# A change to a kernel

A Trainium2 kernel in raw Bass. Each change is traced through the code before it is run; then its result is given, and at the end why.

## The inputs

From the reference program:

~~~python
D_MODEL = 1024
BATCH = 1
SEQ = 512
DEPTH = 2
HEAD_DIM = 64
MOBA_HEADS = 8
MOBA_BLOCK = 256
MOBA_TOPK = 3
MOBA_QCHUNK = 16
DIFF_HEADS = 4
DIFF_HEAD_DIM = 64
DIL_HEADS = 8
DIL_CONFIGS = ((128, 1), (512, 4), (2048, 16))
DIL_BLOCK = 128
MLA_HEADS = 4
MLA_Q_RANK = 256
MLA_KV_RANK = 128
MLA_NOPE_DIM = 128
MLA_ROPE_DIM = 64
MLA_V_DIM = 128
ROPE_THETA = 10000.0
Q_BLOCK = 128
REL_BUCKETS = 32
REL_MAX_DIST = 1024
N_BIAS_HEADS = MOBA_HEADS + DIFF_HEADS + DIL_HEADS
D_FF = 2816
CONV_WIDTH = 3
EPS = 1e-6
NEG = -1e30
N_EVEN = (DEPTH + 1) // 2
N_ODD = DEPTH // 2
MOBA_W = MOBA_HEADS * HEAD_DIM
DIFF_QK_W = DIFF_HEADS * 2 * DIFF_HEAD_DIM
DIFF_V_W = DIFF_HEADS * 2 * DIFF_HEAD_DIM
EVEN_IN_SPLIT = (MOBA_W, MOBA_W, MOBA_W, DIFF_QK_W, DIFF_QK_W, DIFF_V_W)
EVEN_IN = sum(EVEN_IN_SPLIT)
EVEN_MIX = MOBA_W + DIFF_V_W
DIL_W = DIL_HEADS * HEAD_DIM
ODD_IN_SPLIT = (DIL_W, DIL_W, DIL_W, MLA_Q_RANK, MLA_KV_RANK, MLA_ROPE_DIM)
ODD_IN = sum(ODD_IN_SPLIT)
def setup_inputs(seed=0):
    out = dict(first_inputs(seed))
    for name, value in second_inputs(seed + 1).items():
        if name != "x":
            out[name + "_2"] = value
    return out
def setup_inputs(seed=0):
    import zlib
    import numpy as np
    out = dict(_drawn_inputs(seed))
    spreads = {}
    factors = {'diff_lambda': 4.474,
     'diff_subln': 2.765,
     'odd_norm1': 7.144,
     'mla_q_norm': 8.0,
     'mla_kv_norm': 8.0,
     'ffn_conv_b': 3.023,
     'qk_norm_q_2': 7.352,
     'qk_norm_k_2': 6.979,
     'conv_b_2': 4.908}
    for name, (base, spread) in spreads.items():
        noise = np.random.default_rng([zlib.crc32(name.encode()), seed]).standard_normal(out[name].shape)
        drawn = base * np.exp(spread * noise) if base else spread * noise
        out[name] = __import__('jax').numpy.asarray(drawn.astype(out[name].dtype))
    for name, factor in factors.items():
        out[name] = (out[name] * factor).astype(out[name].dtype)
    return out
~~~

## The kernel

This version passes the check below. Parts that the changes do not touch are left out, as marked.

~~~python
from contextlib import ExitStack
import math
import numpy as np
import concourse.bass as bass
from concourse import mybir
F = mybir.dt.float32
FR = mybir.dt.float32r
ALU = mybir.AluOpType
ACT = mybir.ActivationFunctionType
S = 512
P = 128
DT = 8
FT = 22
QT = S // P
EPS = 1e-6
BIG = 1e30
STRIP = 14 * 64
LAYERS2 = 2
SEGMENTS = {
    "moba_q0": (2, 1024), "moba_v": (4, 1024), "moba_qk": (6, 1024),
    "diff_q0": (2, 1024), "diff_v": (4, 1024), "diff_qk": (6, 1024),
    "out0": (8, 1024), "up0": (44, 1024), "down0": (16, 1536),
    "mla_cq": (2, 1024), "dil_v": (4, 1024), "mla_kv": (2, 1024), "dil_q0": (2, 1024), "dil_qk": (6, 1024),
    "mla_head": (4, 768),
    "out1": (8, 1024), "up1": (44, 1024), "down1": (16, 1536),
    "axial_kv": (2, 1024), "pool": (6, 1024), "axial_q": (6, 512), "na_q0": (2, 1024),
    "na_v": (4, 1024), "na_qk": (6, 1024), "merge": (24, 1536), "out2": (8, 1024), "up2": (44, 1024), "down2": (16, 1536),
}
COLS1 = [("even_norm1", 8), ("ffn_norm0", 8), ("odd_norm1", 8), ("ffn_norm1", 8), ("final", 8),
         ("q_norm", 2), ("kv_norm", 1), ("subln", 1), ("conv0", 4 * FT), ("conv1", 4 * FT)]
COLS2 = [("mix_pre", 8), ("mix_post", 8), ("ffn_pre", 8), ("ffn_post", 8), ("b_gate", 24),
         ("gain_q", 1), ("gain_k", 1), ("pool_scale", 4), ("conv2", 8 * FT)]
def column_starts():
    at, n = {}, 0
    for name, k in COLS1 + COLS2:
        at[name] = n
        n += k
    per_layer = sum(k for _, k in COLS2)
    return at, per_layer, n + per_layer * (LAYERS2 - 1) + DT
CAT, CPER, NCOLS = column_starts()
STRIP_PARTS = {"causal": 4, "diff": 4, "na": 2}
def counts(kind, seg=None, fin=0, mix=0):
    c = dict(e=SEGMENTS[seg][0] if seg else 0, a=0, b=0, u=0, g=0, v=0, n=fin, f=0, k=0, s=0, q=0, h=0, x=0, z=0,
             m=0, d=0, r=0, xs=0, st=0, df=0, pl=0, dr=0, dc=0)
    if kind == "x_in":
        c.update(s=1 + DT, q=DT, h=DT)
    elif kind == "v":
        c.update(v=1, f=fin)
    elif kind == "q0":
        c.update(a=1, b=1)
    elif kind in ("causal", "na", "diff"):
        c.update(a=3, b=3, u=32, g=4, st=2 * STRIP_PARTS[kind], d=4 * UNIT_LINKS[kind], df=4 if kind == "diff" else 0,
                 dr=0 if kind == "diff" else 16, dc=0 if kind == "diff" else 4)
    elif kind == "axial":
        c.update(a=3, b=2 + 3, u=32, g=4, d=TURN_LINKS + UNIT_LINKS[kind], r=4, dr=16, dc=4)
    elif kind == "mla":
        c.update(a=8, b=8, u=16, g=4, d=4 * UNIT_LINKS[kind])
    elif kind == "mla_cq":
        c.update(a=1, b=1, f=fin)
    elif kind == "mla_kv":
        c.update(a=1, b=1, d=2)
    elif kind == "norm_small":
        c.update(d=1)
    elif kind == "norm_post":
        c.update(q=DT, h=DT, x=DT, d=DT)
    elif kind == "norm_final":
        c.update(q=DT, h=DT, x=DT)
    elif kind == "out":
        c.update(a=4, b=4, s=DT if mix else 1 + DT, q=DT, h=0 if mix else DT, xs=0 if mix else DT)
    elif kind == "up1":
        c.update(a=FT, b=FT, z=FT, k=1, d=1 + FT * 2)
    elif kind == "up2":
        c.update(a=FT, b=FT, z=FT, k=1, d=1 + FT * 5)
    elif kind == "merge":
        c.update(a=24, b=24, m=8, d=4 * 2)
    elif kind == "axial_kv":
        c.update(b=3, v=1, k=1, d=2 + TURN_LINKS, r=1)
    elif kind == "pool":
        c.update(a=5, pl=4, d=(1 + 2 + 3 + 4) + 4 * 2)
    c["w"] = 1 if kind == "v" else 0
    return c
UNIT_LINKS = {"causal": 0, "na": 2, "diff": 8 + 4 + 1 + 3, "axial": 3 * 3, "mla": 4 + 1}
TURN_LINKS = 2
SUM_STEP = 4
FILL = {"moba": [3, 3, 2, 2, 3, 3, 0, 0], "axial": [3, 3, 2, 0, 0, 0, 0, 0]}
# ... lines 86 to 94 stand in the diff
    ("diff_q0", counts("q0", "diff_q0")), ("diff_v", counts("v", "diff_v")), ("diff", counts("diff", "diff_qk")),
    ("out0", counts("out", "out0")),
    ("up0", counts("up1", "up0")), ("down0", counts("out", "down0")),
    ("mla_cq", counts("mla_cq", "mla_cq", fin=1)), ("norm_cq", counts("norm_small")), ("dil_v", counts("v", "dil_v")),
    ("mla_kv", counts("mla_kv", "mla_kv")), ("norm_ckv", counts("norm_small")), ("dil_q0", counts("q0", "dil_q0")),
    ("dil", counts("causal", "dil_qk")),
    ("mla", counts("mla", "mla_head")),
    ("out1", counts("out", "out1")),
    ("up1", counts("up1", "up1")), ("down1", counts("out", "down1", mix=1)),
    ("norm_final", counts("norm_final", fin=1)),
]
PHASES2 = [
    ("axial_kv", counts("axial_kv", "axial_kv")), ("pool", counts("pool", "pool")),
    ("axial", counts("axial", "axial_q")),
    ("na_q0", counts("q0", "na_q0")), ("na_v", counts("v", "na_v")), ("na", counts("na", "na_qk")),
    ("merge", counts("merge", "merge")), ("out2", counts("out", "out2", mix=1)),
    ("norm_mp", counts("norm_post", fin=1)),
    ("up2", counts("up2", "up2")), ("down2", counts("out", "down2", mix=1)),
    ("norm_fp", counts("norm_post", fin=1)),
]
KEYS = list(PHASES1[0][1])
def starts():
    at, now = {}, {k: 0 for k in KEYS}
    for name, c in PHASES1 + PHASES2:
        at[name] = dict(now)
        now = {k: now[k] + c[k] for k in KEYS}
    per = {k: sum(c[k] for _, c in PHASES2) for k in KEYS}
    return at, per
START, PER = starts()
def here(name, layer=None):
    if layer is None:
        return START[name]
    return {"l": layer, **{k: START[name][k] + layer * PER[k] if PER[k] else START[name][k] for k in KEYS}}
def axial_turn(b, n):
    return {**b, "e": b["e"] + 2 * (n - 1), "a": b["a"] + n - 1, "b": b["b"] + 2 + n - 1, "r": b["r"] + n, "turn": n}
def tile(t, j):
    if isinstance(j, int):
        return t[:, j, :]
    return t[:, bass.ds(j, 1), :].rearrange("p a n -> p (a n)")
def build(nc, x_in, weights, consts, cols_in, lam_in, rel_in, rpb_in, strips_rel, strips_na, out):
    with ExitStack() as ctx:
        def sb(name, shape, dt=F, stack=None):
            return (stack or ctx).enter_context(nc.sbuf_tensor(name, shape, dt))
        def sem(name):
            return ctx.enter_context(nc.semaphore(name))
        x = sb("x", [P, DT, S])
        hl = sb("hl", [P, DT, S], FR)
        region = ExitStack()
        mix = sb("mix", [P, DT, S], F, region)
        region.close()
        hh = sb("hh", [P, DT, S], FR)
        region = ExitStack()
        acth = sb("acth", [P, FT, S], FR, region)
        actl = sb("actl", [P, FT, S], FR, region)
        region.close()
        region = ExitStack()
        yh = sb("yh", [P, 12, S], FR, region)
        yl = sb("yl", [P, 12, S], FR, region)
        inner = ExitStack()
        mh = sb("mh", [P, DT, S], FR, inner)
        ml = sb("ml", [P, DT, S], FR, inner)
        inner.close()
        inner = ExitStack()
        V = sb("V", [P, QT, S], F, inner)
        q_sb = sb("q_sb", [P, S], F, inner)
        k_sb = sb("k_sb", [P, S], F, inner)
        qr_sb = sb("qr_sb", [P, S], F, inner)
        kr_sb = sb("kr_sb", [P, S], F, inner)
        biased = [sb(f"biased{i}", [P, S], F, inner) for i in range(2)]
        probs = [sb(f"probs{i}", [P, S], F, inner) for i in range(2)]
        probsT = [sb(f"probsT{i}", [P, S], F, inner) for i in range(2)]
        y_tok = [sb(f"y_tok{i}", [P, QT, P], F, inner) for i in range(2)]
        strip = [sb(f"strip{i}", [P, STRIP], F, inner) for i in range(2)]
        inner.close()
        region.close()
        region = ExitStack()
        squares = sb("squares", [P, DT, S], F, region)
        region.close()
        fence = sb("fence", [P, 2 * FT * S])
        raw = [sb(f"raw{i}", [P, 1536]) for i in range(2)]
# ... lines 175 to 214 left out
        PA, PB, S0, S1, T0, T1, O0, O1 = (
            ctx.enter_context(nc.psum_tensor(n, [P, S], F))
            for n in ("PA", "PB", "S0", "S1", "T0", "T1", "O0", "O1"))
        SB, TB, OB = (S0, S1), (T0, T1), (O0, O1)
        GATE, VALUE, GELU, PROD = S0, S1, T0, T1
        den_ready, den_copied = sem("den_ready"), sem("den_copied")
# ... lines 221 to 226 left out
        pa_taken, pb_taken = sem("pa_taken"), sem("pb_taken")
# ... lines 228 to 245 left out
        ax_sq, ax_ss, ax_n, ax_rot, ax_done = (sem(n) for n in ("ax_sq", "ax_ss", "ax_n", "ax_rot", "ax_done"))
# ... lines 247 to 260 left out
        def _(sp):
# ... lines 262 to 335 left out
            with sp.Fori(0, LAYERS2) as layer:
                entries("axial_kv", here("axial_kv", layer), layer)
                entries("pool", here("pool", layer), layer)
                entries("axial_q", here("axial", layer), layer)
# ... lines 340 to 371 left out
        def _(pe):
# ... lines 373 to 508 left out
                    if j == DT:
                        pe.wait_ge(*bank_free)
                    qk_part(b, j, j + 1)
                return [lambda j=j: part(j) for j in range(2 * DT)]
            def attention(b, b0, kind, last_parts=(), last_plan=()):
                u = b["u"]
                full = kind in ("na", "axial")
                values = (lambda g, c, k: axial_v[:, k * P + c:k * P + c + 64]) if kind == "axial" else (
                    lambda g, c, k: V[:, k, g * P + c:g * P + c + 64])
                turns = Y_TURN[kind]
                end = turns[3]
                if kind == "axial":
                    parts = sum((q_parts(axial_turn(b, n)) for n in (1, 2, 3)), []) + list(last_parts)
                else:
                    parts = sum((qk_parts({**b, **{n: b[n] + m * g for n, m in (("e", 2), ("a", 1), ("b", 1))}},
                                          *((y_split, 2 * (b["g"] + max(g - 1, 0)) + 1) if kind == "diff" else
                                            (den_copied, b["dc"] + max(g - 1, 0))))
                                 for g in range(3)), []) + list(last_parts)
                slots = FILL[kind] * 3 + list(last_plan)
                slots += [0] * (end + 1 - len(slots))
                assert sum(slots) == len(parts)
                def span(t):
                    return S if full else (t // 2 % 4 + 1) * P
                def score(t):
                    g, head, qt = t // 8, t % 2, t // 2 % 4
                    if kind == "axial":
                        if t % 8 == 0:
                            pe.wait_ge(ax_done, b["r"] + g + 1)
                    elif t == 0:
                        pe.wait_ge(pa_taken, b0["a"] + 2)
                        pe.wait_ge(pb_taken, b0["b"] + 2)
                    elif t % 8 == 0:
                        pe.wait_ge(pa_taken, b["a"] + g + 1)
                        pe.wait_ge(pb_taken, b["b"] + g + 1)
                    if t < 2:
                        pe.wait_ge(v_copied, 4 * b["v"] - 3 + t)
                    pe.wait_ge(s_taken, u + t + 1)
                    r = slice(64 * head, 64 * head + 64)
                    mm(SB[head][:, 0:span(t)], queries[g % 2][r, qt * P:qt * P + P],
                       (axial_key if kind == "axial" else keys[g % 2])[r, 0:span(t)],
                       start=True, stop=True).then_inc(s_ready, 1)
                for t in range(end + 1):
                    if t < 32 and t % 2 == 0:
                        score(t); score(t + 1)
                    if t in turns:
                        (y_turn if kind == "diff" else den_turn)(b, turns.index(t), kind)
                    if kind == "axial" and t < 24 and t % 8 == TURN["sum"]:
                        q_turn(axial_turn(b, t // 8 + 1))
                    for part in parts[sum(slots[:t]):sum(slots[:t + 1])]:
                        part()
                    tt = t - 2
                    if 0 <= tt < 32:
                        if tt < 2:
                            pe.wait_ge(v_copied, 4 * b["v"] - 1 + tt)
                        pe.wait_ge(p_ready, u + tt + 3)
                        pe.wait_ge(pt_copied, u + tt + 1)
                        transposed(tt, span(tt)).then_inc(pt_ready, 1)
                    tv = t - 3
                    if 0 <= tv < 32:
                        if tv == 0:
                            pe.wait_ge(y_split, 2 * b["g"] + 1)
                        g, head = tv // 8, tv % 2
                        if kind == "diff":
                            pe.wait_ge(pt_copied, u + tv + 3)
                            pe.wait_ge(o_taken, u + tv + 1)
                            weighted(tv, span(tv), P, lambda k: V[:, k, g * P:g * P + P]).then_inc(o_ready, 1)
                        elif head:
                            if tv % 8 == 1:
                                pe.wait_ge(o_taken, u + 8 * max(g - 1, 0) + 2)
                            pe.wait_ge(pt_copied, u + tv + 3)
                            weighted_pair(OB[g % 2], tv // 2 % 4, span(tv), lambda head, k: values(g, 64 * head, k))
            def weighted_pair(bank, qt, L, values):
                q = slice(qt * P, qt * P + P)
                for k in range(L // P):
                    for head in range(2):
                        r = slice(64 * head, 64 * head + 64)
                        last = mm(bank[r, q], values(head, k), probsT[head][:, k * P:k * P + P], start=(k == 0),
                                  stop=(k == L // P - 1))
                        if k == L // P - 1:
                            last.then_inc(o_ready, 1)
            def den_turn(b, g, kind):
                pe.wait_ge(den_ready, b["dr"] + 4 * g + 4)
                if g < 3 and kind == "axial":
                    pe.wait_ge(pb_taken, b["b"] + 2 + min(g + 1, 3) + 1)
                elif g < 3:
                    pe.wait_ge(pb_taken, b["b"] + min(g + 2, 3) + 1)
                else:
                    pe.wait_ge(o_taken, b["u"] + 24 + 2)
                for qt in range(QT):
                    for head in range(2):
                        r = rden_of[g % 2][:, 2 * qt + head:2 * qt + head + 1].to_broadcast([P, 64])
                        last = mm((PB if g < 3 else O0)[64 * head:64 * head + 64, qt * P:qt * P + P], r, ident[:, :],
                                  start=True, stop=True)
                last.then_inc(yt_ready, 2)
            def y_turn(b, g, kind):
                pe.wait_ge(y_normed, b["df"] + g + 1)
                if g < 3:
                    pe.wait_ge(pb_taken, b["b"] + min(g + 2, 3) + 1)
                for qt in range(QT):
                    last = nc.tensor.transpose((PB if g < 3 else O0)[:, qt * P:qt * P + P], y_tok[g % 2][:, qt, :],
                                               ident[:, :])
                last.then_inc(yt_ready, 2)
            def q_part(b, lo, hi):
                for k in range(lo, hi):
                    s = k // 4
                    if k == 0:
                        pe.wait_ge(pa_taken, b["a"] + 1)
                    if k % 4 == 0:
                        pe.wait_ge(w_split, b["e"] + s + 3)
                    last = three(PA[:, :], wsl(s, k % 4), hs(k), k == 0, k == DT - 1)
                    if k % 4 == 3:
                        last.then_inc(entry_done, 1)
            def q_parts(b):
                def part(k):
                    if k == 0:
                        pe.wait_ge(ax_done, b["r"])
# ... lines 625 to 631 stand in the diff
            def k_sum(bb, r_):
                pe.wait_ge(pb_taken, bb + 1)
                pe.wait_ge(ax_sq, r_ + 1)
                mm(PB[:, :], onesblk[:, :], tmp[3][:, :], start=True, stop=True).then_inc(ax_ss, 1)
            def q_sum(bb, r_):
                pe.wait_ge(pb_taken, bb + 1)
                pe.wait_ge(ax_sq, r_ + 1)
                for t in range(QT):
                    last = mm(PB[:, 2 * t:2 * t + 2], tmp[3][:, t * P:t * P + P],
                              onesblk[:, :].rearrange("p (h d) -> p h d", h=2)[:, :, 0], start=True, stop=True)
                last.then_inc(ax_ss, 1)
            def turn_rotate(bb, r_, src):
                pe.wait_ge(pb_taken, bb + 2)
                pe.wait_ge(ax_n, r_ + 1)
                mm(PB[:, :], perm[1][:, :], src, start=True, stop=True).then_inc(ax_rot, 1)
            def mla(b):
                with pe.Fori(0, 2) as i:
                    for hd in range(2):
                        bi = {**b, "e": b["e"] + 2 * i + hd, "a": b["a"] + 4 * i + 2 * hd, "b": b["b"] + 4 * i + 2 * hd,
                              "u": b["u"] + 8 * i + 4 * hd, "g": b["g"] + 2 * i + hd, "ml": 2 * i + hd}
                        cq = lambda k: (yh[:, 8 + k, :], yl[:, 8 + k, :])
                        pe.wait_ge(pa_taken, bi["a"] + 1)
                        project(PA[:, :], hd, bi["e"], 2, cq, P, 256).then_inc(qr_ready, 1)
                        pe.wait_ge(pb_taken, bi["b"] + 1)
                        ckv = (yh[:, 10, :], yl[:, 10, :])
                        three(PB[:, :], wsl(hd, 0, P, 512), ckv, True, True).then_inc(kn_ready, 1)
                        pe.wait_ge(pa_taken, bi["a"] + 2)
                        project(PA[:, :], hd, bi["e"], 2, cq, 0, 256).then_inc(qn_ready, 1)
                        pe.wait_ge(qr_raw, bi["ml"] + 1)
                        pe.wait_ge(o_taken, bi["u"] + 2)
                        pe.wait_ge(y_split, 2 * bi["g"] + 1)
                        mm(O0[:, :], perm[0][:, :], tmp[2][:, :], start=True, stop=True).then_inc(qr_rot, 1)
                        pe.wait_ge(pb_taken, bi["b"] + 2)
                        for t in range(QT):
                            c = slice(t * P, t * P + P)
                            W = wsl(hd, 0, P, 640)
                            mm(PB[:, c], yh[:, 10, c], W[0], start=True, stop=False)
                            mm(PB[:, c], yh[:, 10, c], W[1], start=False, stop=False)
                            last = mm(PB[:, c], yl[:, 10, c], W[0], start=False, stop=True)
                        last.then_inc(entry_done, 1)
                        pe.wait_ge(pa_taken, bi["a"] + 3)
                        pe.wait_ge(pb_taken, bi["b"] + 3)
                        pe.wait_ge(qr_done, bi["ml"] + 1)
                        attend(bi, 4, lambda k: V[:, 0, k * P:k * P + P])
            def out_tiles(b, rhs, split_sem, split_at, per_tile, first=0):
                with pe.Fori(first, 4) as i:
                    pe.wait_ge(split_sem, split_at - per_tile)
                    pe.wait_ge(pa_taken, b["a"] + i + 1)
                    project(PA[:, :], 0, b["e"] + 2 * i, rhs=rhs, last_of=(split_sem, split_at)).then_inc(entry_done, 1)
                    pe.wait_ge(pb_taken, b["b"] + i + 1)
                    project(PB[:, :], 1, b["e"] + 2 * i + 1, rhs=rhs).then_inc(entry_done, 1)
            def out_part(b, s, k):
                bank, taken, at = ((PA, pa_taken, b["a"]), (PB, pb_taken, b["b"]))[s]
                if k == 0:
                    pe.wait_ge(taken, at + 1)
                    pe.wait_ge(w_split, b["e"] + s + 3)
                pe.wait_ge(y_split, 2 * (b["g"] - 8 + max(k, 6 if s else 3)) + 3)
                last = three(bank[:, :], wsl(s, k), (yh[:, k, :], yl[:, k, :]), k == 0, k == DT - 1)
                if k == DT - 1:
                    last.then_inc(entry_done, 1)
            def up(b, squared):
                def gate_and_value(i, sum_of=None):
                    pe.wait_ge(pa_taken, b["a"] + i + 1)
                    project(PA[:, :], 0, b["e"] + 2 * i).then_inc(entry_done, 1)
                    pe.wait_ge(pb_taken, b["b"] + i + 1)
                    project(PB[:, :], 1, b["e"] + 2 * i + 1, sum_of=sum_of).then_inc(entry_done, 1)
                if squared:
                    pe.wait_ge(pa_taken, b["a"] + 1)
                    pe.wait_ge(w_split, b["e"] + 3)
                    for k in range(DT):
                        pe.wait_ge(h_ready, b["h"] - DT + k + 1)
                        last = three(PA[:, :], wsl(0, k), hs(k), k == 0, k == DT - 1)
                        if k == DT - 1:
                            last.then_inc(entry_done, 1)
                        if k > 0:
                            sum_square(b, k - 1)
                    sum_square(b, DT - 1)
                    pe.wait_ge(pb_taken, b["b"] + 1)
                    project(PB[:, :], 1, b["e"] + 1).then_inc(entry_done, 1)
                else:
# ... lines 712 to 736 left out
            def branch_part(b, k):
                if k == 0:
                    pe.wait_ge(pb_taken, b["b"] + 1)
                    pe.wait_ge(den_copied, b["dc"] - 1)
# ... lines 741 to 816 left out
            attention(H("moba"), H("moba_q0"), "moba", qk_parts(H("diff_q0"), den_copied, 3),
# ... lines 818 to 842 left out
            with pe.Fori(0, LAYERS2) as l:
                axial_kv(H("axial_kv", l)); pool_tiles(H("pool", l), H("axial_kv", l), H("axial", l));
                q0 = H("na_q0", l)
                attention(H("axial", l), None, "axial", qk_parts(q0, den_copied, q0["dc"] - 1, after_turns=q0["r"]),
# ... lines 847 to 857 left out
        def _(act):
# ... lines 859 to 861 left out
            def root(b, copy=True):
                act.wait_ge(st_ready, b["n"] + 1)
                A(rsT, O1[:, 0:8].rearrange("p (t two) -> p t two", two=2)[:, :, 0], ACT.Sqrt, scale=1.0 / 1024,
# ... lines 865 to 868 left out
            def sum_root(b):
                act.wait_ge(sum_ready, b["k"] + 1)
                A(acc[:, :], O1[:, :], ACT.Sqrt, scale=1.0 / 1024, bias=eps[:, 0:1]).then_inc(root_ready, 1)
            def renew(j, gain_at, buf):
                A(tile(hh, j), tile(x, j), ACT.Copy, scale=cols[:, bass.ds(gain_at + j, 1)]).then_inc(hh_ready, 1)
                A(buf, tile(x, j), ACT.Square).then_inc(sq_ready, 1)
            def renew_out(b, gain_at):
                with act.Fori(0, 4) as i:
                    for j, (bank, taken) in enumerate(((PA, pa_taken), (PB, pb_taken))):
                        n = 2 * i + j
                        act.wait_ge(xs_ready, b["xs"] + n + 1)
                        A(tile(hh, n), bank[:, :], ACT.Copy, scale=cols[:, bass.ds(gain_at + n, 1)]).then_inc(hh_ready, 1)
# ... lines 881 to 897 left out
            def norm_small(src, n, D, at, dst):
# ... lines 899 to 901 left out
                A(tmp[2][:, :], O0[:, :], ACT.Sqrt, scale=1.0 / D, bias=eps[:, 0:1]).then_inc(sm_std, 1)
# ... lines 903 to 905 left out
            def soften(u, t, L):
                act.wait_ge(s_taken, u + t + 3)
                act.wait_ge(pt_ready, u + t + 1)
                A(probs[t % 2][:, 0:L], biased[t % 2][:, 0:L], ACT.Exp, scale=-1.0, bias=mn[:, t % 8:t % 8 + 1],
# ... lines 910 to 927 left out
            def attention(b, kind, ytile, early=None, gain=None):
                u, turns = b["u"], Y_TURN[kind]
                full = kind in ("na", "axial")
                scale = SUBG if kind == "diff" else 1.0
                act.wait_ge(o_taken, u + 2)
                for t in range(turns[3] + (2 if kind == "diff" else 4)):
# ... lines 934 to 940 left out
                    if kind == "axial" and t < 24:
                        bn = axial_turn(b, t // 8 + 1)
                        if t % 8 == TURN["square"]:
                            q_square(bn["a"] + 2, gain)
                        if t % 8 == TURN["root"]:
                            q_root(bn["r"])
                    if kind == "diff" and t >= 12 and t % 8 == 4:
                        g = (t - 12) // 8
                        act.wait_ge(yn_ss, 4 * b["df"] + 4 * g + 4)
                        A(rs4[:, 4:8], ss[:, 0:4], ACT.Sqrt, scale=1.0 / P, bias=eps[:, 0:1]).then_inc(yn_std, 1)
                    if t - 1 in turns:
                        g = turns.index(t - 1)
                        act.wait_ge(yt_ready, 2 * (b["g"] + g) + 3)
                        if kind == "diff":
                            A(tile(yh, ytile + g), (PB if g < 3 else O0)[:, :], ACT.Copy, scale=scale).then_inc(y_hi, 2)
                        else:
                            act.wait_ge(y_split, 2 * (b["g"] + max(g - 1, 0)) + 1)
                            A(flat_y(g), (PB if g < 3 else O0)[:, :], ACT.Copy).then_inc(den_copied, 1)
# ... lines 959 to 965 left out
            def q_square(at, gain):
                turn_square(pa_taken, at)
                A(turned_q, tmp[2][:, :], ACT.Copy, scale=gain).then_inc(ax_n, 1)
            def k_root(r_):
                act.wait_ge(ax_ss, r_ + 1)
                A(tmp[3][:, :], PB[:, :], ACT.Sqrt, scale=1.0 / 64, bias=eps[:, 0:1]).then_inc(pb_taken, 1)
            def q_root(r_):
                act.wait_ge(ax_ss, r_ + 1)
                A(rq_root, PB[:, 0:8], ACT.Sqrt, scale=1.0 / 64, bias=eps[:, 0:1]).then_inc(pb_taken, 1)
            def mla(b):
                with act.Fori(0, 2) as i:
                    for hd in range(2):
# ... lines 978 to 983 left out
                        A(q_sb[:, :], PA[:, :], ACT.Copy, scale=-MLA_SCALE).then_inc(pa_taken, 1)
# ... lines 985 to 1004 left out
            SUBG = stats[:, 53:54]
# ... lines 1006 to 1018 left out
            for j in range(DT):
                act.wait_ge(x_arrived[j // 2], 16)
                A(hh[:, j, :], x[:, j, :], ACT.Copy, scale=cols[:, CAT["even_norm1"] + j:CAT["even_norm1"] + j + 1]
# ... lines 1022 to 1028 left out
            root(H("moba_v"))
# ... lines 1030 to 1034 left out
            root(b)
# ... lines 1036 to 1044 left out
            root(b, False); renew_norm(b, CAT["mix_pre"])
            with act.Fori(0, LAYERS2) as l:
# ... lines 1047 to 1049 left out
                b, ax = H("pool", l), H("axial", l)
# ... lines 1051 to 1055 left out
                for g, bank in enumerate((S0, S1, T0, T1)):
# ... lines 1057 to 1060 left out
                    A(yh[:, 4 + g, :], bank[:, :], ACT.Copy, scale=cols[:, bass.ds(CAT["pool_scale"] + l * CPER + g, 1)]
                      ).then_inc(pool_yhi, 1)
                q_root(ax["r"])
                attention(ax, "axial", 0, gain=gain)
# ... lines 1065 to 1067 left out
                root(H("norm_mp", l), False); renew_norm(H("norm_mp", l), CAT["ffn_pre"] + l * CPER)
                sum_root(H("up2", l)); up(H("up2", l), ACT.Gelu_apprx_tanh)
                square_out(H("down2", l), 2)
                root(H("norm_fp", l), False); renew_norm(H("norm_fp", l), CAT["mix_pre"] + (l + 1) * CPER)
        @block.vector
        def _(dve):
# ... lines 1074 to 1152 left out
            def score(u, t, kind, L, bias):
# ... lines 1154 to 1156 left out
                if kind == "axial":
# ... lines 1158 to 1164 left out
            def invert(u, t):
# ... lines 1166 to 1173 left out
            def units(b, n, ytile):
                u, g = b["u"], b["g"]
                for t in range(n + 4):
                    if t < n:
                        score(u, t, "mla", (t + 1) * P, causal[:, (3 - t) * P:S])
                    if 0 <= t - 2 < n:
                        invert(u, t - 2)
# ... lines 1181 to 1191 left out
            def y_divide(b, g):
                dve.wait_ge(o_ready, b["u"] + 8 * g + 8 + 2)
                dve.wait_ge(den_copied, b["dc"] + g + 1)
# ... lines 1195 to 1238 left out
            def attention(b, kind, ytile, after=None):
                u, turns = b["u"], Y_TURN[kind]
                full = kind in ("na", "axial")
# ... lines 1242 to 1244 left out
                chain_at(b["d"] + (TURN_LINKS if kind == "axial" else 0))
                if kind == "na":
                    mask_strip(0, 0, arrived(0)); mask_strip(0, 1, arrived(0))
                for t in range(turns[3] + (3 if kind == "diff" else 5)):
# ... lines 1249 to 1257 left out
                    if kind == "diff":
                        if 0 <= t - 2 < 32:
                            invert(u, t - 2)
# ... lines 1261 to 1264 left out
                    if kind == "axial" and t < 24:
                        bn = axial_turn(b, g + 1)
                        if t % 8 == TURN["scale"]:
                            scale_q(bn)
                        if t % 8 == TURN["cosine"]:
                            q_cosine(bn["r"])
                        if t % 8 == TURN["turn"]:
                            q_turned(bn)
                        if t % 8 == TURN["invert"]:
# ... lines 1274 to 1277 left out
                    if kind != "axial" and t < 24 and t % 8 == K_AT:
# ... lines 1279 to 1296 left out
                done((1 if kind == "axial" else 4) * UNIT_LINKS.get(kind, UNIT_LINKS["causal"]))
# ... lines 1298 to 1309 left out
            def turn(c, bb, r_, dst):
# ... lines 1311 to 1315 left out
            def q_turned(b):
                dve.wait_ge(ax_rot, b["r"] + 1)
                link(STT(out=PA[:, :], in0=PA[:, :], scalar=-0.125, in1=rope[:, 1, :], op0=ALU.mult, op1=ALU.mult))
                TT(queries[b["turn"] % 2][:, :], tmp[0][:, :], PA[:, :], ALU.add).then_inc(ax_done, 1)
# ... lines 1320 to 1453 left out
            def pooling(b, kv, ax, l):
# ... lines 1455 to 1479 left out
                turn(1.0, kv["b"] + 1, kv["r"], axial_key[:, :])
# ... lines 1481 to 1492 left out
                turn(-0.125, ax["b"], ax["r"], q_sb[:, :])
            SUBG = stats[:, 53:54]
# ... lines 1495 to 1551 left out
            with dve.Fori(0, LAYERS2) as l:
                axial_kv(H("axial_kv", l), l)
                pooling(H("pool", l), H("axial_kv", l), H("axial", l), l)
                attention(H("axial", l), "axial", 0, H("na_q0", l))
# ... lines 1556 to 1568 left out
PHASE_OF = {"moba_qk": "moba", "diff_qk": "diff", "dil_qk": "dil", "mla_head": "mla", "axial_q": "axial", "na_qk": "na"}
# ... lines 1570 to 1620 left out
    both = interleave(stationary(q), stationary(k))
# ... lines 1622 to 1708 left out
~~~

## The check

Each version is built for the chip and then run in the instruction-level simulator with its race detector on. The run must end, and the outputs must be finite and agree with the reference within bounds. A version can fail by a data race, a semaphore race, a deadlock, NaN or inf, wrong values, a read of memory that it has not written, or a refusal by the build. The simulator fills memory that was never written with NaN and refuses most reads of bytes that still belong to an earlier tile.

## Change 1, to the kernel above

~~~diff
--- before.py
+++ after.py
@@ -86,9 +86,9 @@
 FILL["diff"] = FILL["dil"] = FILL["na"] = FILL["moba"]
 Q_AT, K_AT = 3, 6
 Y_TURN = {"moba": (15, 23, 27, 35), "diff": (15, 23, 30, 38)}
-Y_TURN["axial"] = (11, 19, 27, 35)
+Y_TURN["axial"] = (15, 23, 27, 35)
 Y_TURN["dil"] = Y_TURN["na"] = Y_TURN["moba"]
-TURN = dict(scale=3, square=4, sum=5, cosine=5, turn=6, root=6, invert=7)
+TURN = dict(scale=3, square=3, sum=5, cosine=5, turn=6, root=6, invert=7)
 PHASES1 = [
     ("x_in", counts("x_in")),
     ("moba_q0", counts("q0", "moba_q0")), ("moba_v", counts("v", "moba_v", fin=1)), ("moba", counts("causal", "moba_qk")),
@@ -625,7 +625,8 @@
                     q_part(b, k, k + 1)
                 return [lambda k=k: part(k) for k in range(DT)]
             def q_turn(b):
-                pe.wait_ge(den_copied, b["dc"] + b["turn"] - 1)
+                if b["turn"] > 2:
+                    pe.wait_ge(den_copied, b["dc"] + b["turn"] - 2)
                 q_sum(b["b"], b["r"])
                 pe.wait_ge(ax_n, b["r"] + 1)
                 mm(PA[:, :], perm[1][:, :], turned_q, start=True, stop=True).then_inc(ax_rot, 1)
~~~

### Trace

1. Hunks.
 - Hunk 1 alters `Y_TURN["axial"]` from (11, 19, 27, 35) to (15, 23, 27, 35). This moves `den_turn` on PE (bank PB, or O0 for g=3) and its copy on ScalarE. It also moves `TURN["square"]` from 4 to 3, which moves `q_square` (tmp[2], tmp[3], `turned_q`, `ax_n`).
 - Hunk 2 alters `q_turn`: the wait `den_copied >= dc+turn-1` becomes `dc+turn-2`, and only for turn 3. It touches PB and `den_copied`.

2. Values of `pb_taken` in axial. A phase starts with b+1 available, as `pb_taken >= bb+1` for the first use shows. Turn 0 takes PB twice, giving b+3. Each `q_root` of turns 1, 2, 3 adds one: b+4, b+5, b+6. `axial_turn` gives bb = b+2+n-1, so `q_sum` waits for b+3, b+4, b+5. These agree.

3. Does an earlier `q_square` at t=3 block anything? It reaches `turn_square(pa_taken, at)` with `bn["a"]+2`, presumably met by the DVE's `scale_q` at t=3. The PE parts for a turn are placed 3, 3, 2 in t=0..2, so PA is complete by then. The PE needs `ax_n` only at t=5. No printed cycle appears; the body of `turn_square` and what runs just before it are left out.

4. Is the looser `q_turn` wait right? Turn 1, t=5: no den turn of this phase has touched PB, and previous-phase copies were awaited by earlier PB users only in unseen lines or through parts. Turn 2, t=13: `den_turn` 0 now comes at t=15, so there is no copy to await. Turn 3, t=21: it awaits dc+1, the copy of den turn 0. That matches the new order of PB users: sum1, sum2, den0, sum3, den1, den2.

5. The other direction: is `den_turn` held until the preceding sum has been read? Its unchanged wait is `pb_taken >= b["b"] + 2 + min(g + 1, 3) + 1`. For g=0 that is b+4, which `q_root` of turn 1 meets. Before the change den turn 0 ran at t=11, after sum1 and before sum2, so b+4 was exact. Now sum2 is issued at t=13 into `PB[:, 2*t:2*t+2]`, columns 0..7, and its reader `A(rq_root, PB[:, 0:8], ...)` brings the count to b+5. The den turn at t=15 accepts b+4 and writes all 512 columns of PB. For g=1 at t=23 it accepts b+5, while sum3 (t=21) is released only by b+6. For g=2, b+6 is right.

6. Could another PE wait close this indirectly? After sum2 the PE waits for `ax_n`, raised by `q_square`, which ScalarE runs at its t=11, before `q_root` at t=14. At PE t=14, `score(14)` and `score(15)` wait for `s_taken` up to u+16, the DVE's take of unit 13. The DVE's use of the root is at `TURN["invert"]`, t=15, which is later. `transposed(12)` waits for `p_ready >= u+15`, the Exp of unit 12. Its call stands in left-out lines, but `soften` needs only the score and the older transpose, and in the print it sits ahead of the turn block, so unit 12 is softened no later than `q_root` at t=14 in the natural layout. `weighted_pair` waits for the copy of unit 11. `FILL` gives no parts at t=13..15. `den_ready >= dr+4` concerns units 0..7 only. None of these names the turn-2 root.

7. Order by engine does not help either: PE and ScalarE are independent, and the Trainium skill's PSUM page says a TensorE write with a ScalarE read of one bank and quadrant at once is a collision. The non-axial branch, with the same turns 15 and 23, uses `min(g + 2, 3)`, one take more, which agrees with step 5.

8. The den1-to-den2 reuse of PB at 23 and 27: the copy of den 1 is at ScalarE t=24. What orders it partly lies in omitted lines, so it stays undecided; moba runs the same pair of turns. The later `qk_parts(q0, den_copied, q0["dc"] - 1, ...)` waits for dc+3, the copy of den turn 2, which holds.

9. Weighing. No printed cycle or illegal operand is found. The first fault met is den turn 0 overwriting PB while `q_root` of turn 2 may still have to read it, repeated for den turn 1 against turn 3. A bad root would also spoil the scores, but the detector should meet the unordered accesses first. The remaining doubt is whether an unseen line orders them. Forecast: a data race on PB.

Verdict before the run: it fails with a data race (chance of passing: 7 in 100).

### Result

The version failed with a data race.

~~~text
PsumBankConflict: PSUM bank conflict (core 0): Activation READ(PB) and the earlier PE WRITE(PB) both use PSUM bank 1, partitions 0-31, and nothing orders them: the earlier instruction is PE instruction #5900 and engine Activation is only synchronized with PE instructions through #5892.
Prior Instruction I-5955 :  PE Matmult out=[dt.float32@PB_set+384:[[512, 64], [1, 128]]] in=[dt.float32@ident_set:[[128, 128], [1, 128]], dt.float32@stats_set+22:[[128, 128], [0, 64]]] start_tensor_calc=True stop_tensor_calc=True tile_size=(128, 64) tile_position=(0, 0) 
Current Instruction I-9629 : ACT Activation wait:S[ax_ss]>=R[Activation_tmp_9626] out=[dt.float32@stats_set+100:[[128, 128], [1, 8]]] in=[dt.float32@PB_set:[[512, 128], [1, 8]], dt.float32@eps_set:[[1, 128], [1, 1]], 0.015625, 0] func=ActivationFunctionType.Sqrt  update:S[pb_taken]++1
~~~

## Trying a fix

Step 5 found it: PE #5900, an `ident` matmul into `PB+384`, is `den_turn`; the Activation Sqrt over `PB[:, 0:8]`, which increments `pb_taken`, is `q_root`. A repair must make den turns 0 and 1 await one more take; `min(g + 2, 3)` supplies both, leaving turn 2 unchanged.

~~~diff
--- before.py
+++ after.py
@@ -590,5 +590,5 @@
                 pe.wait_ge(den_ready, b["dr"] + 4 * g + 4)
                 if g < 3 and kind == "axial":
-                    pe.wait_ge(pb_taken, b["b"] + 2 + min(g + 1, 3) + 1)
+                    pe.wait_ge(pb_taken, b["b"] + 2 + min(g + 2, 3) + 1)
                 elif g < 3:
                     pe.wait_ge(pb_taken, b["b"] + min(g + 2, 3) + 1)
~~~

The axial den turns now await b+5, b+6 and b+6, so the roots of turns 2 and 3 have read PB first. The new risk is a cycle, but those roots stand at t=14 and t=22, need sums issued at 13 and 21, and precede the den turns at 15 and 23. Reuse of PB between 23 and 27 rests on left-out lines; `na` runs the same turns over full rows. A pass is likely. Chance of passing: 87 in 100.

The patched version passed the check.

The pass bears out the cause and the arithmetic: the patch cures the fault, since den turns 0 and 1 now await the roots that read PB before them, and both hunks of the change stay. It gives up the freedom of those two matmul groups to start before that read. The non-axial branch already had the same `min(g + 2, 3)`, without the 2 added for the takes of turn 0. The patched version was not run on a chip.

## Why change 1 failed

The Trainium skill's PSUM page decides it: two engines on one bank and quadrant must be ordered, whichever columns they touch. Before the change, den turn 0 lay between sums 1 and 2, so b+4 covered every earlier read, and `q_turn` held sum 2 until that den turn was copied.

On a chip the overwrite could give wrong root values, and simultaneous access raises a collision error; not run.

The trace in hindsight. The forecast was right, by the real cause. Step 5 decided it, and the result shows that the indirect waits searched in step 6 do not order the pair. Step 3 rested on the unprinted `turn_square`, step 4 on unseen lines for earlier PB users, step 6 on the unprinted place of the `soften` call. Step 8's doubt about reusing PB at t=23 and t=27 is settled for the simulator: the patched version, with the same turns, passes.

To carry over. When a change moves a user of a shared PSUM bank past another user, recount the threshold of every counting wait on that bank, in both directions; here one wait was adapted and its counterpart in `den_turn` was not.
